# A change to a kernel

A Trainium2 kernel in raw Bass. Each change is traced through the code before it is run; then its result is given, and at the end why.

## The inputs

From the reference program:

~~~python
D_MODEL = 1024
BATCH = 1
SEQ = 256
DEPTH = 1
GRID_W = 64
SSM_HEADS = 16
SSM_HEAD_DIM = 64
SSM_INNER = SSM_HEADS * SSM_HEAD_DIM
SSM_GROUPS = 2
SSM_STATE = 128
SSM_CONV = 5
SSM_CHUNK = 128
CONV_CH = SSM_INNER + 2 * SSM_GROUPS * SSM_STATE
ATTN_HEADS = 8
ATTN_KV_HEADS = 2
ATTN_HEAD_DIM = 128
ATTN_Q_WIDTH = ATTN_HEADS * ATTN_HEAD_DIM
ATTN_KV_WIDTH = ATTN_KV_HEADS * ATTN_HEAD_DIM
ATTN_Q_BLOCK = 128
ROPE_THETA = 10000.0
ROPE_AXIS_DIM = ATTN_HEAD_DIM // 2
N_BRANCHES = 2
Z_END = SSM_INNER
XBC_END = Z_END + CONV_CH
DTF_END = XBC_END + SSM_HEADS
DTB_END = DTF_END + SSM_HEADS
Q_END = DTB_END + ATTN_Q_WIDTH
K_END = Q_END + ATTN_KV_WIDTH
V_END = K_END + ATTN_KV_WIDTH
IN_COLS = V_END + N_BRANCHES * D_MODEL
SPLITS = [Z_END, XBC_END, DTF_END, DTB_END, Q_END, K_END, V_END]
N_EXPERTS = 32
TOP_K = 4
D_EXPERT = D_MODEL
SWIGLU_LIMIT = 7.0
SWIGLU_ALPHA = 1.702
MOE_BLOCK = 128
NORM_EPS = 1e-6
kernel_name = "hybrid_ssd_axial_gqa_moe_encoder"
~~~

The reference program's inputs, by name, type and shape:

~~~text
x: float32 [1, 256, 1024]
g_mix: float32 [1, 1024]
w_in: float32 [1, 1024, 6176]
conv_w: float32 [1, 5, 1536]
conv_b: float32 [1, 1536]
dt_bias_f: float32 [1, 16]
dt_bias_b: float32 [1, 16]
a_log_f: float32 [1, 16]
a_log_b: float32 [1, 16]
d_skip: float32 [1, 16]
g_ssm: float32 [1, 1024]
q_norm_g: float32 [1, 128]
k_norm_g: float32 [1, 128]
w_br_ssm: float32 [1, 1024, 1024]
w_br_attn: float32 [1, 1024, 1024]
w_out: float32 [1, 1024, 1024]
g_ffn: float32 [1, 1024]
w_router: float32 [1, 1024, 32]
b_router: float32 [1, 32]
w_mlp1: float32 [1, 32, 1024, 2048]
b_mlp1: float32 [1, 32, 2048]
w_mlp2: float32 [1, 32, 1024, 1024]
b_mlp2: float32 [1, 32, 1024]
g_final: float32 [1024]
~~~

## The kernel

This version passes the check below. Parts that the changes do not touch are left out, as marked.

~~~python
# ... lines 1 to 3 stand in the diff
F32 = mybir.dt.float32
I32 = mybir.dt.int32
ALU = mybir.AluOpType
ACT = mybir.ActivationFunctionType
AXX = mybir.AxisListType.X
P = 128
D = 1024
SEQ = 256
TT = SEQ // P
KD = D // P
# ... lines 14 to 21 left out
AD = 128
# ... lines 23 to 26 left out
NE = 32
TOPK = 4
DE = D
LIMIT = 7.0
ALPHA = 1.702
EPS = 1e-6
CAP = 64
NPASS = SEQ // CAP
NEG = -1e30
# ... lines 36 to 44 stand in the diff
N_ROWS = R_CW + CONV * XBC_TILES
C_ID, C_LE, C_GE, C_ONE, C_NEGF, C_ZERO, C_NEGB = (P * i for i in range(7))
# ... lines 47 to 53 stand in the diff
    c = np.zeros((P, N_CONST), np.float32)
    c[:, C_ID:C_ID + P] = r[:, None] == r[None, :]
    c[:, C_LE:C_LE + P] = r[:, None] <= r[None, :]
    c[:, C_GE:C_GE + P] = r[:, None] >= r[None, :]
    c[:, C_ONE:C_ONE + P] = 1.0
# ... lines 59 to 64 stand in the diff
    for axis, pos in enumerate((tok // 64, tok % 64)):
        ang = (pos.astype(np.float32)[:, None] * inv).astype(np.float32)
        cos, sin = np.cos(ang).astype(np.float32), np.sin(ang).astype(np.float32)
# ... lines 68 to 71 left out
                c[:, C_SIN + o:C_SIN + o + half] = sign * sin[t * P:(t + 1) * P]
    return c
def encoder_layer(nc, x, g_mix, w_in, conv_w, conv_b, dt_bias_f, dt_bias_b, a_log_f, a_log_b, d_skip,
# ... lines 75 to 87 stand in the diff
        siluz = over[:, 7168:9216].rearrange("p (m l) -> p m l", m=KD)
        b1raw = over[0:NE, 7168:9216]
        qk = over[:, 9216:11776].rearrange("p (t n) -> p t n", t=TT)
        kT = over[:, 11776:12288].rearrange("p (h l) -> p h l", h=KVH)
# ... lines 92 to 97 stand in the diff
        dskr = sb("dskr", [8, 2])
        dske = sb("dske", [8, P])
        b1T = sb("b1T", [P, NE, 16])
# ... lines 101 to 112 left out
        arena = sb("arena", [P, 10000])
# ... lines 114 to 119 left out
        probT = arena[:, 7680:8192].rearrange("p (i q) -> p i q", i=TT)
        ropeb = arena[:, 3584:4096].rearrange("p (t n) -> p t n", t=TT)
        xp = arena[:, 8192:9232].rearrange("p (b m l) -> p b m l", b=2, m=2)
# ... lines 123 to 146 stand in the diff
        over_i = sb("over_i", [P, 1], I32)
        ident = cst[:, C_ID:C_ID + P]
        m_le = cst[:, C_LE:C_LE + P]
# ... lines 150 to 156 stand in the diff
        gfin_in = sem("gfin_in"); out_done = sem("out_done")
        act_step = sem("act_step"); dve_step = sem("dve_step"); pool_step = sem("pool_step")
        moe_dve_step = sem("moe_dve_step")
        dsk_ready = sem("dsk_ready"); prm_ready = sem("prm_ready"); prm_taken = sem("prm_taken")
        xsq_ready = sem("xsq_ready"); xr_ready = sem("xr_ready"); h_ready = sem("h_ready")
        hT_psum = sem("hT_psum"); hT_ready = sem("hT_ready")
        unit_taken = sem("unit_taken")
        xp_ready = sem("xp_ready"); conv_done = sem("conv_done"); silu_done = sem("silu_done")
        dt_psum = sem("dt_psum"); dt_in = sem("dt_in"); dt_exp = sem("dt_exp"); a_ready = sem("a_ready")
        acs_psum = sem("acs_psum"); acsN_ready = sem("acsN_ready"); acsT_psum = sem("acsT_psum")
        acsT_ready = sem("acsT_ready")
        xN_psum = sem("xN_psum"); xN_ready = sem("xN_ready"); cb_psum = sem("cb_psum"); cb_ready = sem("cb_ready")
        qsq_ready = sem("qsq_ready"); qr_ready = sem("qr_ready"); roped_ready = sem("roped_ready")
        qT_psum = sem("qT_psum"); qT_ready = sem("qT_ready")
        seg_psum = sem("seg_psum"); seg_masked = sem("seg_masked"); seg_exp = sem("seg_exp"); g_ready = sem("g_ready")
        sc_psum = sem("sc_psum"); sc_max = sem("sc_max"); sc_exp = sem("sc_exp"); prob_ready = sem("prob_ready")
        probT_psum = sem("probT_psum"); probT_ready = sem("probT_ready")
        o_psum = sem("o_psum"); o_ready = sem("o_ready")
        y_psum = sem("y_psum"); yz_ready = sem("yz_ready"); ysq_ready = sem("ysq_ready"); ysq_added = sem("ysq_added")
        yg_ready = sem("yg_ready")
        gate_ready = sem("gate_ready")
        ssq_psum = sem("ssq_psum"); ssq_ready = sem("ssq_ready"); rB_ready = sem("rB_ready")
        mix_ready = sem("mix_ready"); x1sq_ready = sem("x1sq_ready")
        x1r_ready = sem("x1r_ready"); h2_ready = sem("h2_ready"); h2T_psum = sem("h2T_psum"); h2T_ready = sem("h2T_ready")
# ... lines 181 to 202 stand in the diff
            if n < U_Z:
                return cols(w_in[0], XBC0 + n * UW)
            if n < U_K:
# ... lines 206 to 219 left out
        w1v = w_mlp1[0].rearrange("e (k p) n -> e p k n", p=P)
        w2v = w_mlp2[0].rearrange("e (k p) n -> e p k n", p=P)
        def k_view(s):
            return ring[:, s, :].rearrange("p (k n) -> p k n", k=KD)
        def chain(eng, semaphore, base=0):
            n = [0]
            def link(ins):
                n[0] += 1
                ins.then_inc(semaphore, 1)
                eng.wait_ge(semaphore, base + n[0])
            link.count = n
            return link
        block = ctx.enter_context(nc.Block())
        @block.sync
        def _(sp):
# ... lines 235 to 241 stand in the diff
                    k = 2 * (q - KD)
                    src = w2v[bass.ds(e, 1), :, k:k + 2, :].rearrange("a p k n -> (a p) k n")
                dst = ring[:, s, :] if q < KD else ring[:, s, :].rearrange("p (k n) -> p k n", k=2)
                sp.dma_start(dst, src).then_inc(slot_full[s], 16)
            for n in range(N_MIX):
# ... lines 247 to 264 stand in the diff
            sp.dma_start(out[0, P:SEQ, :], hN[:, 1, :]).then_inc(out_done, 16)
            sp.wait_ge(out_done, 32)
        @block.tensor
        def _(pe):
# ... lines 269 to 272 left out
            nc.tensor.transpose(bank[6][:, N_ROWS:N_ROWS + 8], dske[:, :], ident[0:8, 0:8]).then_inc(prm_ready, 1)
# ... lines 274 to 278 left out
            def to_T(ready, psum_sem):
# ... lines 280 to 442 left out
            for t in range(TT):
                for hf in range(2):
                    nc.tensor.matmul(bank[2 + 2 * t + hf][:, :], wT[:, t * P:(t + 1) * P], b2s[:, hf * 512:(hf + 1) * 512],
                                     start=True, stop=True).then_inc(b2_psum, 1)
# ... lines 447 to 517 stand in the diff
            act.dma_start(xres[:, :, :], x[0].rearrange("(t p) d -> p t d", p=P)).then_inc(x_in, 16)
            act.dma_start(cst[:, :], consts).then_inc(c_in, 16)
            for r, src in ((R_GMIX, g_mix[0].rearrange("(k p) -> k p", p=P)), (R_GSSM, g_ssm[0].rearrange("(k p) -> k p", p=P)),
                           (R_GFFN, g_ffn[0].rearrange("(k p) -> k p", p=P)), (R_CB, conv_b[0].rearrange("(k p) -> k p", p=P)),
                           (R_CW, conv_w[0].rearrange("j (k p) -> (j k) p", p=P))):
                act.dma_start(prm[r:r + src.shape[0], :], src).then_inc(row_in, 16)
# ... lines 524 to 526 left out
            at = 0
            for v in (dt_bias_f, dt_bias_b, a_log_f, a_log_b, b_router, k_norm_g, q_norm_g):
                act.dma_start(vec[:, at:at + v.shape[1]], v[0].partition_broadcast(P)).then_inc(vec_in, 16)
# ... lines 530 to 573 left out
            def qT_copy(v):
                act.wait_ge(qT_psum, v + 1)
                dst = kT if v == 0 else qT[:, 2 * v - 2:2 * v, :]
# ... lines 577 to 592 left out
            def score_exps(h):
# ... lines 594 to 596 left out
                for t in range(TT):
                    last = nc.scalar.activation(prob[:, t, :], bank[4][:, t * 256:(t + 1) * 256], ACT.Exp,
                                                bias=stat[:, 12 + t:13 + t], scale=float(AD) ** -0.5,
# ... lines 600 to 603 left out
            for g in range(8):
                act.wait_ge(unit_done, U_G + g + 1)
                nc.scalar.activation(sig[:, 2 * g:2 * g + 2, :], bank[(U_G + g) % 2][:, :].rearrange("p (m l) -> p m l", m=2),
                                     ACT.Exp, scale=-1.0).then_inc(unit_taken, 1)
# ... lines 608 to 610 left out
                nc.scalar.activation(probT[:, :, :], bank[5][:, :].rearrange("p (i q) -> p i q", i=TT), ACT.Copy).then_inc(probT_ready, 1)
# ... lines 612 to 615 left out
                nc.scalar.activation(qT[:, g, :], bank[6][:, 0:256], ACT.Copy).then_inc(o_ready, 1)
                act.wait_ge(yz_ready, 2 * g + 2)
                if g >= 1:
                    act.wait_ge(ysq_added, g)
                nc.scalar.activation(sqb, xbcT[:, g, :], ACT.Square).then_inc(ysq_ready, 1)
                nc.scalar.activation(xbcT[:, g, :], xbcT[:, g, :], ACT.Copy, scale=prmT[:, R_GSSM + g:R_GSSM + g + 1]).then_inc(yg_ready, 1)
# ... lines 622 to 653 stand in the diff
        def _(pool):
            link = chain(pool, pool_step)
            link(nc.gpsimd.memset(xp, 0.0))
# ... lines 657 to 664 left out
            rsqrt_mean(0, TT, D).then_inc(xr_ready, 1)
# ... lines 666 to 679 left out
        def _(dve):
# ... lines 681 to 695 left out
            for u in range(6):
                dve.wait_ge(unit_taken, U_XBC + u + 1)
                for j in range(CONV):
                    for mm in range(2):
                        m = 2 * u + mm
                        wcol = prmT[:, R_CW + j * XBC_TILES + m:R_CW + j * XBC_TILES + m + 1]
                        src = xp[:, u % 2, mm, j:j + SEQ]
# ... lines 703 to 727 left out
            def rope(v):
# ... lines 729 to 738 left out
                for t in range(TT):
                    cosv = cst[:, C_COS + t * AD:C_COS + (t + 1) * AD].unsqueeze(1).to_broadcast([P, 2, AD])
                    V.tensor_tensor(new[:, t], raw[:, t], cosv, ALU.mult)
                    for hf in range(2):
                        o = hf * 32
                        sn = cst[:, C_SIN + t * AD:C_SIN + (t + 1) * AD].rearrange("p (a c) -> p a c", a=2)[:, :, o:o + 32]
# ... lines 745 to 813 left out
            for u in range(4):
                n = U_BA + u
                dve.wait_ge(unit_done, n + 1)
                V.tensor_tensor(hT[:, 2 * u:2 * u + 2, :], bank[n % 2][:, :].rearrange("p (m l) -> p m l", m=2),
                                sig[:, KD + 2 * u:KD + 2 * u + 2, :], ALU.mult).then_inc(unit_taken, 1)
            dve.wait_ge(unit_taken, U_BS)
            dve.wait_ge(rB_ready, 1)
            for u in range(4):
                n = U_BS + u
                dve.wait_ge(unit_done, n + 1)
                s = sig[:, 2 * u:2 * u + 2, :]
                link(V.tensor_tensor(s, s, rB.unsqueeze(1).to_broadcast([P, 2, SEQ]), ALU.mult))
# ... lines 826 to 840 stand in the diff
            for t in range(TT):
                last = V.max(top8[:, t, :], lgt[:, t, :])
            link(last)
            V.tensor_scalar(stat[:, 26:28], top8[:, :, 0:1].rearrange("p t a -> p (t a)"), -1.0, None, ALU.mult)
            for t in range(TT):
                v4 = top8[:, t, TOPK - 1:TOPK]
                V.tensor_scalar(msk[:, t, :], lgt[:, t, :], v4, None, ALU.is_gt)
# ... lines 848 to 853 stand in the diff
                last = V.tensor_tensor_scan(eqc[:, t, :], eqm[:, t, :], eqm[:, t, :], 0.0, ALU.add, ALU.bypass)
            link(last)
# ... lines 856 to 858 left out
            V.tensor_tensor(msk, msk, eqm, ALU.add).then_inc(w_ready, 1)
# ... lines 860 to 868 left out
            link(V.memset(rankm[:, :, :], -1.0))
            link(V.tensor_tensor(rankm[:, :, 0:NE], bank[7][:, 0:2 * NE].rearrange("p (t e) -> p t e", t=TT), msk, ALU.mult))
# ... lines 871 to 923 stand in the diff
                V.scalar_tensor_tensor(hN[:, t, :], xres[:, t, :], stat[:, 30 + t:31 + t], gfin, ALU.mult, ALU.mult).then_inc(fin_ready, 1)
_INS = ["x", "g_mix", "w_in", "conv_w", "conv_b", "dt_bias_f", "dt_bias_b", "a_log_f", "a_log_b", "d_skip",
# ... lines 926 to 946 left out
~~~

## The check

Each version is built for the chip and then run in the instruction-level simulator with its race detector on. The run must end, and the outputs must be finite and agree with the reference within bounds. A version can fail by a data race, a semaphore race, a deadlock, NaN or inf, wrong values, a read of memory that it has not written, or a refusal by the build. The simulator fills memory that was never written with NaN and refuses most reads of bytes that still belong to an earlier tile. The race detector takes semaphore waits and drains, with what follows from them, as order. Queue order serves between TensorE's matmuls and transposes, except in the row-tile case below; on another engine it does not order a compute instruction's write after an earlier compute instruction's read, whatever the distance. It also counts as data races, when nothing orders them, two engines on one PSUM bank and 32-partition quadrant, reads included; two matmuls from different row tiles of one tiling mode into one bank and quadrant; and two Pool instructions in which different Q7 cores both read or both write the same 16 partitions, the cores being counted from each operand's start partition. A wait on an engine's compute instruction covers its earlier compute instructions. Most reads of SBUF or PSUM bytes last written under another tensor's name are refused, padding included.

## Change 1, to the kernel above

~~~diff
--- before.py
+++ after.py
@@ -1,3 +1,4 @@
+import math
 import concourse.bass as bass
 from concourse import mybir
 from contextlib import ExitStack
@@ -36,9 +37,15 @@
 UW = 256
 UNIT = KD * UW
 RING_MIX = 10
-RING = 16
+RING = 8
 EXP_UNITS = 12
 BODY = 4
+NSPLIT = 4
+DIRECT = (3, 9)
+SPLIT = tuple(q for q in range(EXP_UNITS) if q not in DIRECT)
+SPE = len(SPLIT)
+BF16 = mybir.dt.bfloat16
+F32R = mybir.dt.float32r
 U_XBC, U_Z, U_K, U_Q, U_V, U_G, U_BA, U_BS, U_O = 0, 6, 10, 11, 15, 16, 24, 28, 32
 N_MIX = 36
 R_GMIX, R_GSSM, R_GFFN, R_CB, R_CW = 0, 8, 16, 24, 36
@@ -47,7 +54,9 @@
 C_IOTA = 7 * P
 C_COS = C_IOTA + CAP
 C_SIN = C_COS + TT * AD
-N_CONST = C_SIN + TT * AD
+C_SUM = C_SIN + TT * AD
+N_CONST = C_SUM + CAP
+SLAB = 212000
 def shape_constants():
     import numpy as np
     r = np.arange(P)
@@ -59,6 +68,7 @@
     c[:, C_NEGF:C_NEGF + P] = np.where(r[:, None] > r[None, :], NEG, 0.0)
     c[:, C_NEGB:C_NEGB + P] = np.where(r[:, None] < r[None, :], NEG, 0.0)
     c[:, C_IOTA:C_IOTA + CAP] = np.arange(CAP)[None, :]
+    c[:, C_SUM:C_SUM + CAP] = (r[:, None] % CAP) == np.arange(CAP)[None, :]
     half = AD // 4
     inv = np.float32(10000.0) ** (-np.arange(0, AD // 2, 2, dtype=np.float32) / np.float32(AD // 2))
     tok = np.arange(SEQ)
@@ -75,13 +85,24 @@
                   g_ssm, q_norm_g, k_norm_g, w_br_ssm, w_br_attn, w_out, g_ffn, w_router, b_router,
                   w_mlp1, b_mlp1, w_mlp2, b_mlp2, g_final, consts, out):
     with ExitStack() as ctx:
-        def sb(name, shape, dt=F32):
-            return ctx.enter_context(nc.sbuf_tensor(name, shape, dt))
+        base = -(-nc.sbuf_base // 32) * 32
+        ctx.enter_context(nc.sbuf_tensor("slab", [P, (SLAB + 32) // 4], F32))
+        top = [base]
+        place_of = {}
+        def sb(name, shape, dt=F32, at=None):
+            size = int(math.prod(shape[1:])) * mybir.dt.size(dt)
+            off = top[0] if at is None else at
+            place_of[name] = off
+            if at is None:
+                top[0] += -(-size // 32) * 32
+                assert top[0] <= base + SLAB
+            return nc.alloc_sbuf_tensor_at(name, shape, dt, offset=off)
         def sem(name):
             return ctx.enter_context(nc.semaphore(name))
         bank = [ctx.enter_context(nc.psum_tensor(f"bank{i}", [P, 512], F32)) for i in range(8)]
-        ring = sb("ring", [P, RING, UNIT])
-        over = ring[:, RING_MIX:RING, :].rearrange("p a b -> p (a b)")
+        ring = sb("ring", [P, RING_MIX, UNIT])
+        over = sb("over", [P, 12288])
+        split = sb("split", [P, NSPLIT, 2, UNIT], F32R, at=place_of["ring"] + RING * UNIT * 4)
         sig = over[:, 0:4096].rearrange("p (m l) -> p m l", m=16)
         roped = over[:, 0:2560].rearrange("p (t n) -> p t n", t=TT)
         xbcT = over[:, 4096:7168].rearrange("p (m l) -> p m l", m=XBC_TILES)
@@ -92,6 +113,9 @@
         xres = sb("xres", [P, TT, D])
         hN = sb("hN", [P, TT, D])
         hT = sb("hT", [P, KD, SEQ])
+        xs = sb("xs", [P, KD, P], F32R, at=place_of["hN"])
+        as_ = sb("as", [P, KD, P], F32R, at=place_of["hN"] + KD * P * 4)
+        hb3 = sb("hb3", [P, TT, D], BF16, at=place_of["hT"])
         cst = sb("cst", [P, N_CONST])
         prm = sb("prm", [P, P])
         prmT = sb("prmT", [P, N_ROWS + 8])
@@ -123,24 +147,27 @@
         sqacc = arena[:, 9232:9488]
         sqb = arena[:, 9488:9744]
         rB = arena[:, 9744:10000]
-        slotP = arena[:, 0:256].rearrange("p (b t s) -> p b t s", b=2, t=TT)
-        slotW = arena[:, 256:768].rearrange("p (b t e s) -> p b t e s", b=2, t=TT, e=2)
-        xT = arena[:, 768:1792].rearrange("p (b k s) -> p b k s", b=2, k=KD)
-        ga = arena[:, 1792:2304]
-        ub = arena[:, 2304:2816]
-        sg = arena[:, 2816:3328]
-        actT = arena[:, 3328:4352].rearrange("p (b k s) -> p b k s", b=2, k=KD)
-        yTs = arena[:, 4352:5376].rearrange("p (k e s) -> p k e s", k=KD, e=2)
-        ys = arena[:, 5376:6400]
-        slotWT = arena[:, 7696:7952]
-        gfin = arena[:, 6400:7424]
-        b2s = arena[0:NE, 5376:6400]
-        wT = arena[0:NE, 7952:8208]
-        msk = arena[:, 7424:7488].rearrange("p (t e) -> p t e", t=TT)
-        lgt = arena[:, 7488:7552].rearrange("p (t e) -> p t e", t=TT)
-        top8 = arena[:, 7552:7568].rearrange("p (t e) -> p t e", t=TT)
-        eqm = arena[:, 7568:7632].rearrange("p (t e) -> p t e", t=TT)
-        eqc = arena[:, 7632:7696].rearrange("p (t e) -> p t e", t=TT)
+        slotW = arena[:, 0:512].rearrange("p (b t s) -> p b t s", b=2, t=TT)
+        x32 = arena[:, 512:1024].rearrange("p (k s) -> p k s", k=KD)
+        ga = arena[:, 1024:1536]
+        ub = arena[:, 1536:2048]
+        act32 = ub.rearrange("p (k s) -> p k s", k=KD)
+        wT = arena[0:NE, 1024:1280]
+        sg = arena[:, 2048:2560]
+        hs = arena[:, 2560:4608]
+        ysb = arena[:, 4608:5632]
+        b2s = arena[0:NE, 4608:5632]
+        slotWT = arena[:, 5632:5888]
+        gfin = arena[:, 5888:6912]
+        msk = arena[:, 6912:6976].rearrange("p (t e) -> p t e", t=TT)
+        lgt = arena[:, 6976:7040].rearrange("p (t e) -> p t e", t=TT)
+        top8 = arena[:, 7040:7056].rearrange("p (t e) -> p t e", t=TT)
+        eqm = arena[:, 7056:7120].rearrange("p (t e) -> p t e", t=TT)
+        eqc = arena[:, 7120:7184].rearrange("p (t e) -> p t e", t=TT)
+        hb1 = sb("hb1", [P, TT, D], BF16, at=place_of["arena"] + 4 * 7184)
+        hb2 = sb("hb2", [P, TT, D], BF16, at=place_of["arena"] + 4 * (7184 + 1024))
+        hb = (hb1, hb2, hb3)
+        slotP = sb("slotP", [P, 2, TT, CAP], BF16, at=place_of["arena"] + 4 * (7184 + 2048))
         rankm = sb("rankm", [P, TT, NE + 1])
         wtok = sb("wtok", [P, TT, NE + 1])
         cnt = sb("cnt", [P, 2])
@@ -150,7 +177,8 @@
         m_ge = cst[:, C_GE:C_GE + P]
         ones = cst[:, C_ONE:C_ONE + P]
         iota = cst[:, C_IOTA:C_IOTA + CAP]
-        slot_full = [sem(f"slot_full{i}") for i in range(RING)]
+        sum_id = cst[:, C_SUM:C_SUM + CAP]
+        slot_full = [sem(f"slot_full{i}") for i in range(RING_MIX)]
         unit_done = sem("unit_done")
         c_in = sem("c_in"); x_in = sem("x_in"); row_in = sem("row_in"); b1_in = sem("b1_in")
         vec_in = sem("vec_in"); dsk_in = sem("dsk_in"); wdt_in = sem("wdt_in"); late_in = sem("late_in")
@@ -181,22 +209,34 @@
         lg_psum = sem("lg_psum"); lmax_ready = sem("lmax_ready"); lexp_ready = sem("lexp_ready")
         w_ready = sem("w_ready"); wT_psum = sem("wT_psum"); wT_ready = sem("wT_ready")
         b2_psum = sem("b2_psum"); route_ready = sem("route_ready")
-        p_ready = sem("p_ready"); x_psum = sem("x_psum"); xT_ready = sem("xT_ready")
+        p_ready = sem("p_ready"); x_psum = sem("x_psum"); xs_ready = sem("xs_ready")
         ga_ready = sem("ga_ready"); sg_ready = sem("sg_ready"); actT_ready = sem("actT_ready")
-        yTs_ready = sem("yTs_ready"); pw_psum = sem("pw_psum"); pw_ready = sem("pw_ready")
-        yt_psum = sem("yt_psum"); ys_ready = sem("ys_ready"); c_psum = sem("c_psum"); c_added = sem("c_added")
-        fsq_ready = sem("fsq_ready"); fr_ready = sem("fr_ready"); fin_ready = sem("fin_ready")
+        hi_ready = sem("hi_ready"); lo_ready = sem("lo_ready"); hs_ready = sem("hs_ready"); t_psum = sem("t_psum"); pw_psum = sem("pw_psum"); pw_ready = sem("pw_ready")
+        hb_ready = sem("hb_ready"); res_ready = sem("res_ready"); ys_ready = sem("ys_ready"); c_psum = sem("c_psum"); c_added = sem("c_added")
+        over_full = sem("over_full"); over_place = sem("over_place"); over_x = sem("over_x"); over_xr = sem("over_xr")
+        over_h = sem("over_h"); over_ga = sem("over_ga"); over_sg = sem("over_sg"); over_act = sem("over_act")
+        over_y = sem("over_y"); over_ys = sem("over_ys"); over_c = sem("over_c"); over_added = sem("over_added")
+        over_step = sem("over_step")
+        fsq_ready = sem("fsq_ready"); fr_ready = sem("fr_ready"); fin_ready = sem("fin_ready"); sum_done = sem("sum_done")
         def mix_slot(n):
             return n % RING_MIX
-        def moe_slot(j):
-            return (j + N_MIX) % RING_MIX if j < RING_MIX else j
+        def moe_slot(u):
+            return (u + 6) % RING
         def mix_full(eng, n):
             eng.wait_ge(slot_full[mix_slot(n)], 16 * (n // RING_MIX + 1))
         def mix_loads(s):
             return len([n for n in range(N_MIX) if mix_slot(n) == s])
         def moe_full(eng, i, u):
-            s = moe_slot(u % RING)
+            s = moe_slot(u)
             eng.wait_ge(slot_full[s], 16 * (mix_loads(s) + u // RING + 1) + i * (16 * BODY * EXP_UNITS // RING))
+        def unit_used(eng, i, u):
+            eng.wait_ge(unit_done, i * (BODY * EXP_UNITS) + (N_MIX + u + 1))
+        def split_at(c, n):
+            return c * EXP_UNITS + SPLIT[n], c * SPE + n
+        def buffer_free(eng, i, c, n):
+            r = c * SPE + n - NSPLIT
+            c0, n0 = r // SPE, r % SPE
+            unit_used(eng, i, c0 * EXP_UNITS + SPLIT[n0])
         def cols(w, c0):
             return w.rearrange("(k p) n -> p k n", p=P)[:, :, c0:c0 + UW]
         def mix_src(n):
@@ -235,7 +275,7 @@
             def load_moe(i, u):
                 e = i * BODY + u // EXP_UNITS
                 q = u % EXP_UNITS
-                s = moe_slot(u % RING)
+                s = moe_slot(u)
                 if q < KD:
                     src = w1v[bass.ds(e, 1), :, q, :].rearrange("a p n -> (a p) n")
                 else:
@@ -247,18 +287,44 @@
                 if n >= RING_MIX:
                     sp.wait_ge(unit_done, n - RING_MIX + 1)
                 sp.dma_start(k_view(mix_slot(n)), mix_src(n)).then_inc(slot_full[mix_slot(n)], 16)
+            def slot_free(i, u):
+                v = u - RING
+                c, q = v // EXP_UNITS, v % EXP_UNITS
+                if q in DIRECT:
+                    unit_used(sp, i, v)
+                else:
+                    sp.wait_ge(lo_ready, i * (BODY * SPE) + (c * SPE + SPLIT.index(q) + 1))
             for u in range(BODY * EXP_UNITS):
-                if u < RING_MIX:
-                    sp.wait_ge(unit_done, N_MIX - RING_MIX + u + 1)
-                elif u == RING_MIX:
-                    sp.wait_ge(mix_ready, 4)
-                elif u >= RING:
-                    sp.wait_ge(unit_done, N_MIX + u - RING + 1)
+                if u < RING:
+                    last_mix = max(n for n in range(N_MIX) if mix_slot(n) == moe_slot(u))
+                    sp.wait_ge(unit_done, last_mix + 1)
+                else:
+                    slot_free(0, u)
                 load_moe(0, u)
             with sp.Fori(1, NE // BODY) as i:
                 for u in range(BODY * EXP_UNITS):
-                    sp.wait_ge(unit_done, i * (BODY * EXP_UNITS) + (N_MIX + u - RING + 1))
+                    slot_free(i, u)
                     load_moe(i, u)
+            sp.wait_ge(route_ready, 1)
+            again = sp.value_load(over_i[0:1, 0:1], min_val=0, max_val=1)
+            with sp.If(again > 0):
+                with sp.Fori(0, NE) as e:
+                    for r in range(NPASS - 1):
+                        for q in range(EXP_UNITS):
+                            if q == 0 and r == 0:
+                                sp.wait_ge(over_y, e * (NPASS - 1) + 1)
+                            elif q == 0:
+                                sp.wait_ge(over_y, e * (NPASS - 1) + (r + 1))
+                            if q == KD:
+                                sp.wait_ge(over_h, e * (NPASS - 1) + (r + 1))
+                            if q < KD:
+                                src = w1v[bass.ds(e, 1), :, q, :].rearrange("a p n -> (a p) n")
+                                dst = ring[:, q, :]
+                            else:
+                                k = 2 * (q - KD)
+                                src = w2v[bass.ds(e, 1), :, k:k + 2, :].rearrange("a p k n -> (a p) k n")
+                                dst = ring[:, q - KD, :].rearrange("p (k n) -> p k n", k=2)
+                            sp.dma_start(dst, src).then_inc(over_full, 16)
             sp.wait_ge(fin_ready, 1)
             sp.dma_start(out[0, 0:P, :], hN[:, 0, :]).then_inc(out_done, 16)
             sp.wait_ge(fin_ready, 2)
@@ -447,71 +513,115 @@
             def gather(par):
                 for k in range(KD):
                     for t in range(TT):
-                        last = nc.tensor.matmul(bank[2][:, k * CAP:(k + 1) * CAP], hN[:, t, k * P:(k + 1) * P],
-                                                slotP[:, par, t, :], start=(k == 0 and t == 0),
-                                                stop=(k == KD - 1 and t == TT - 1), skip_group_check=True)
-                last.then_inc(x_psum, 1)
-            def mlp1(par, k, w):
-                for m in range(16):
-                    last = nc.tensor.matmul(bank[m // 8][:, (m % 8) * CAP:(m % 8 + 1) * CAP], w[:, m * P:(m + 1) * P],
-                                            xT[:, par, k, :], start=(k == 0 and m % 8 == 0),
-                                            stop=(k == KD - 1 and m % 8 == 7), skip_group_check=True)
+                        for part in (2, 1, 0):
+                            last = nc.tensor.matmul(bank[6][:, k * CAP:(k + 1) * CAP], hb[part][:, t, k * P:(k + 1) * P],
+                                                    slotP[:, par, t, :], start=(t == 0 and part == 2),
+                                                    stop=(t == TT - 1 and part == 0))
                 return last
-            def mlp2(par, k, w):
-                for m in range(KD):
-                    last = nc.tensor.matmul(bank[3][:, m * CAP:(m + 1) * CAP], w[:, m * P:(m + 1) * P],
-                                            actT[:, par, k, :], start=(k == 0 and m == 0),
-                                            stop=(k == KD - 1 and m == KD - 1), skip_group_check=True)
+            def slot_transposes(par):
+                for t in range(TT):
+                    last = nc.tensor.transpose(bank[7][:, t * P:(t + 1) * P], slotW[:, par, t, :], ident)
                 return last
-            def slot_transposes(pb):
-                for t in range(TT):
-                    last = nc.tensor.transpose(bank[7][:, t * P:(t + 1) * P],
-                                               slotW[:, pb, t, :, :].rearrange("p e s -> p (e s)"), ident)
-                last.then_inc(pw_psum, 1)
-            def y_transposes():
-                for k in range(KD):
-                    last = nc.tensor.transpose(bank[4 + k // 4][:, (k % 4) * P:(k % 4 + 1) * P],
-                                               yTs[:, k, :, :].rearrange("p e s -> p (e s)"), ident)
-                last.then_inc(yt_psum, 1)
-            def combine(q):
-                nc.tensor.matmul(bank[6 + q % 2][:, :], slotWT[:, (q // 2) * P:(q // 2 + 1) * P],
-                                 ys[:, (q % 2) * 512:(q % 2 + 1) * 512], start=True, stop=True).then_inc(c_psum, 1)
+            def combine(q, rows):
+                return nc.tensor.matmul(bank[q][:, :], slotWT[0:rows, (q // 2) * P:(q // 2 + 1) * P],
+                                        ysb[0:rows, (q % 2) * 512:(q % 2 + 1) * 512], start=True, stop=True)
+            def layer_unit(i, c, q, tokens, tokens32, banks, first, last_k):
+                u = c * EXP_UNITS + q
+                nb = len(banks)
+                tiles = UNIT // (512 * nb)
+                k0 = q if tiles == 1 else 2 * (q - KD)
+                if q in DIRECT:
+                    moe_full(pe, i, u)
+                    w = ring[:, moe_slot(u), :]
+                    for a in range(tiles):
+                        for n, b in enumerate(banks):
+                            o = (a * nb + n) * 512
+                            last = nc.tensor.matmul(bank[b][0:CAP, :], tokens32[:, k0 + a, :], w[:, o:o + 512],
+                                                    start=False, stop=False, skip_group_check=True)
+                else:
+                    _, sn = split_at(c, SPLIT.index(q))
+                    for part, ready in ((0, hi_ready), (1, lo_ready)):
+                        pe.wait_ge(ready, i * (BODY * SPE) + (sn + 1))
+                        for a in range(tiles):
+                            for n, b in enumerate(banks):
+                                o = (a * nb + n) * 512
+                                last = nc.tensor.matmul(
+                                    bank[b][:, :], tokens[:, k0 + a, :], split[:, sn % NSPLIT, part, o:o + 512],
+                                    start=(q == first and a == 0 and part == 0),
+                                    stop=(q == last_k and a == tiles - 1 and part == 1), skip_group_check=True)
+                last.then_inc(unit_done, 1)
+            def sum_transposed(n):
+                for m in range(4 * n, 4 * n + 4):
+                    last = nc.tensor.matmul(bank[4 + m // 8][:, (m % 8) * CAP:(m % 8 + 1) * CAP], hs[:, m * P:(m + 1) * P],
+                                            sum_id, start=True, stop=True)
+                return last
+            def expert(i, c, final):
+                e = i * BODY + c
+                pe.wait_ge(xs_ready, e + 1)
+                pe.wait_ge(c_added, e * 4 + 1)
+                for q in range(KD):
+                    layer_unit(i, c, q, xs, x32, (0, 1, 2, 3), 0, KD - 1)
+                if not final:
+                    pe.wait_ge(p_ready, e + 2)
+                    gather((c + 1) % 2).then_inc(x_psum, 1)
+                for n in range(4):
+                    pe.wait_ge(hs_ready, e * 4 + (n + 1))
+                    last = sum_transposed(n)
+                last.then_inc(t_psum, 1)
+                pe.wait_ge(ys_ready, e + 1)
+                for q in range(4):
+                    last = combine(q, P)
+                last.then_inc(c_psum, 1)
+                slot_transposes(c % 2).then_inc(pw_psum, 1)
+                pe.wait_ge(actT_ready, e + 1)
+                for q in range(KD, EXP_UNITS):
+                    layer_unit(i, c, q, as_, act32, (4, 5), KD, EXP_UNITS - 1)
             pe.wait_ge(p_ready, 1)
+            pe.wait_ge(hb_ready, 4)
+            gather(0).then_inc(x_psum, 1)
+            with pe.Fori(0, NE // BODY - 1) as i:
+                for c in range(BODY):
+                    expert(i, c, False)
+            for c in range(BODY):
+                expert(NE // BODY - 1, c, c == BODY - 1)
+            pe.wait_ge(ys_ready, 1 + NE)
+            pe.wait_ge(pw_ready, NE)
+            pe.wait_ge(c_added, 4 * NE + 1)
+            for q in range(4):
+                last = combine(q, P)
+            last.then_inc(c_psum, 1)
             pe.wait_ge(route_ready, 1)
-            gather(0)
-            with pe.Fori(0, NE // BODY) as i:
-                for c in range(BODY):
-                    e = i * BODY + c
-                    par = c % 2
-                    pe.wait_ge(xT_ready, e + 1)
-                    for k in range(KD):
-                        u = c * EXP_UNITS + k
-                        moe_full(pe, i, u)
-                        last = mlp1(par, k, ring[:, moe_slot(u % RING), :])
-                        last.then_inc(unit_done, 1)
-                    pe.wait_ge(p_ready, e + 2)
-                    gather((c + 1) % 2)
-                    pe.wait_ge(actT_ready, e + 1)
-                    if par == 1:
-                        pe.wait_ge(yTs_ready, e)
-                    for kk in range(4):
-                        u = c * EXP_UNITS + KD + kk
-                        moe_full(pe, i, u)
-                        w = ring[:, moe_slot(u % RING), :].rearrange("p (k n) -> p k n", k=2)
-                        mlp2(par, 2 * kk, w[:, 0, :])
-                        last = mlp2(par, 2 * kk + 1, w[:, 1, :])
-                        last.then_inc(unit_done, 1)
-                    if par == 1:
-                        pair = i * 2 + c // 2
-                        slot_transposes(c // 2)
-                        pe.wait_ge(yTs_ready, e + 1)
-                        y_transposes()
-                        pe.wait_ge(pw_ready, pair + 1)
-                        pe.wait_ge(ys_ready, pair + 1)
+            again = pe.value_load(over_i[0:1, 0:1], min_val=0, max_val=1)
+            with pe.If(again > 0):
+                pe.wait_ge(c_added, 4 * NE + 5)
+                nc.tensor.transpose(bank[7][:, 0:P], slotW[:, 0, 0, :], ident).then_inc(over_y, 1)
+                with pe.Fori(0, NE) as e:
+                    for r in range(NPASS - 1):
+                        n = e * (NPASS - 1) + (r + 1)
+                        pe.wait_ge(over_place, n)
+                        gather(0)
+                        slot_transposes(0).then_inc(over_x, 1)
+                        pe.wait_ge(over_xr, n)
+                        pe.wait_ge(over_full, n * (16 * EXP_UNITS) - 16 * (EXP_UNITS - KD))
+                        for k in range(KD):
+                            for m in range(16):
+                                last = nc.tensor.matmul(bank[4 + m // 8][:, (m % 8) * CAP:(m % 8 + 1) * CAP],
+                                                        ring[:, k, m * P:(m + 1) * P], x32[:, k, :],
+                                                        start=(k == 0 and m % 8 == 0), stop=(k == KD - 1 and m % 8 == 7),
+                                                        skip_group_check=True)
+                        last.then_inc(over_h, 1)
+                        pe.wait_ge(over_act, n)
+                        pe.wait_ge(over_full, n * (16 * EXP_UNITS))
+                        for k in range(KD):
+                            for hf in range(2):
+                                o = (k % 2) * D + hf * 512
+                                last = nc.tensor.matmul(bank[hf][0:CAP, :], act32[:, k, :], ring[:, k // 2, o:o + 512],
+                                                        start=(k == 0), stop=(k == KD - 1))
+                        last.then_inc(over_y, 1)
+                        pe.wait_ge(over_ys, n)
                         for q in range(4):
-                            if q >= 2:
-                                pe.wait_ge(c_added, pair * 4 + q - 1)
-                            combine(q)
+                            last = combine(q, CAP)
+                        last.then_inc(over_c, 1)
         @block.scalar
         def _(act):
             link = chain(act, act_step)
@@ -622,32 +732,76 @@
             act.dma_start(b2s, b_mlp2[0]).then_inc(late_in, 16)
             act.wait_ge(ssq_psum, 1)
             nc.scalar.activation(rB, bank[7][:, 256:512], ACT.Copy, bias=EPS, scale=1.0 / D).then_inc(ssq_ready, 1)
+            def hi_split(i, c, n):
+                u, sn = split_at(c, n)
+                moe_full(act, i, u)
+                nc.scalar.activation(split[:, sn % NSPLIT, 0, :], ring[:, moe_slot(u), :], ACT.Copy).then_inc(hi_ready, 1)
+            act.wait_ge(unit_done, U_O)
+            act.wait_ge(mix_ready, 4)
+            for n in range(NSPLIT):
+                hi_split(0, 0, n)
             act.wait_ge(unit_taken, N_MIX)
             for t in range(TT):
                 nc.scalar.activation(hN[:, t, :], xres[:, t, :], ACT.Square, accum_out=stat[:, 20 + t:21 + t]).then_inc(x1sq_ready, 1)
+            act.wait_ge(h2_ready, 2)
+            nc.scalar.activation(hb1[:, :, :], hN[:, :, :], ACT.Copy).then_inc(hb_ready, 1)
+            act.wait_ge(res_ready, 1)
+            nc.scalar.activation(hb2[:, :, :], hs, ACT.Copy).then_inc(hb_ready, 1)
             act.wait_ge(lmax_ready, 1)
             for t in range(TT):
                 last = nc.scalar.activation(lgt[:, t, :], lgt[:, t, :], ACT.Exp, bias=stat[:, 26 + t:27 + t])
             last.then_inc(lexp_ready, 1)
+            act.wait_ge(res_ready, 2)
             act.wait_ge(wT_psum, 1)
             nc.scalar.activation(wT[:, :], bank[0][0:NE, 0:SEQ], ACT.Copy).then_inc(wT_ready, 1)
             act.wait_ge(wT_ready, 1)
             act.dma_start(gfin, g_final.partition_broadcast(P)).then_inc(gfin_in, 16)
-            with act.Fori(0, NE // BODY) as i:
+            act.wait_ge(b2_psum, 4)
+            nc.scalar.activation(hb3[:, :, :], hs, ACT.Copy).then_inc(hb_ready, 1)
+            def expert(i, c, final):
+                e = i * BODY + c
+                for n in range(NSPLIT, SPE):
+                    buffer_free(act, i, c, n)
+                    hi_split(i, c, n)
+                unit_used(act, i, c * EXP_UNITS + KD - 1)
+                for n in range(4):
+                    nc.scalar.activation(hs[:, n * 512:(n + 1) * 512], bank[n][:, :], ACT.Copy).then_inc(hs_ready, 1)
+                if not final:
+                    buffer_free(act, i, c + 1, 0)
+                    hi_split(i, c + 1, 0)
+                act.wait_ge(ga_ready, e + 1)
+                nc.scalar.activation(sg, ga, ACT.Sigmoid, scale=ALPHA).then_inc(sg_ready, 1)
+                act.wait_ge(pw_psum, e + 1)
+                nc.scalar.activation(slotWT, bank[7][:, 0:256], ACT.Copy).then_inc(pw_ready, 1)
+                if not final:
+                    for n in (1, 2):
+                        buffer_free(act, i, c + 1, n)
+                        hi_split(i, c + 1, n)
+                unit_used(act, i, c * EXP_UNITS + EXP_UNITS - 1)
+                nc.scalar.activation(ysb[:, 0:512], bank[4][:, :], ACT.Copy)
+                nc.scalar.activation(ysb[:, 512:1024], bank[5][:, :], ACT.Copy).then_inc(ys_ready, 1)
+                if not final:
+                    buffer_free(act, i, c + 1, 3)
+                    hi_split(i, c + 1, 3)
+            with act.Fori(0, NE // BODY - 1) as i:
                 for c in range(BODY):
-                    e = i * BODY + c
-                    act.wait_ge(ga_ready, e + 1)
-                    nc.scalar.activation(sg, ga, ACT.Sigmoid, scale=ALPHA).then_inc(sg_ready, 1)
-                    act.wait_ge(unit_done, e * EXP_UNITS + (N_MIX + EXP_UNITS))
-                    nc.scalar.activation(yTs[:, :, c % 2, :], bank[3][:, :].rearrange("p (k s) -> p k s", k=KD), ACT.Copy).then_inc(yTs_ready, 1)
-                    if c % 2 == 1:
-                        pair = i * 2 + c // 2
-                        act.wait_ge(pw_psum, pair + 1)
-                        nc.scalar.activation(slotWT, bank[7][:, 0:256], ACT.Copy).then_inc(pw_ready, 1)
-                        act.wait_ge(yt_psum, pair + 1)
-                        nc.scalar.activation(ys[:, 0:512], bank[4][:, :], ACT.Copy)
-                        nc.scalar.activation(ys[:, 512:1024], bank[5][:, :], ACT.Copy).then_inc(ys_ready, 1)
-            act.wait_ge(c_added, 2 * NE)
+                    expert(i, c, False)
+            for c in range(BODY):
+                expert(NE // BODY - 1, c, c == BODY - 1)
+            act.wait_ge(route_ready, 1)
+            again = act.value_load(over_i[0:1, 0:1], min_val=0, max_val=1)
+            with act.If(again > 0):
+                with act.Fori(0, NE) as e:
+                    for r in range(NPASS - 1):
+                        n = e * (NPASS - 1) + (r + 1)
+                        act.wait_ge(over_x, n)
+                        nc.scalar.activation(slotWT, bank[7][:, 0:256], ACT.Copy)
+                        act.wait_ge(over_ga, n)
+                        nc.scalar.activation(sg, ga, ACT.Sigmoid, scale=ALPHA).then_inc(over_sg, 1)
+                        act.wait_ge(over_y, n + 1)
+                        nc.scalar.activation(ysb[0:CAP, 0:512], bank[0][0:CAP, :], ACT.Copy)
+                        nc.scalar.activation(ysb[0:CAP, 512:1024], bank[1][0:CAP, :], ACT.Copy).then_inc(over_ys, 1)
+            act.wait_ge(sum_done, 1)
             for t in range(TT):
                 nc.scalar.activation(hN[:, t, :], xres[:, t, :], ACT.Square, accum_out=stat[:, 30 + t:31 + t]).then_inc(fsq_ready, 1)
         @block.gpsimd
@@ -826,15 +980,24 @@
                 V.tensor_tensor(s, s, bank[n % 2][:, :].rearrange("p (m l) -> p m l", m=2), ALU.mult).then_inc(unit_taken, 1)
                 dve.wait_ge(unit_taken, n + 1)
                 V.tensor_tensor(hT[:, 2 * u:2 * u + 2, :], hT[:, 2 * u:2 * u + 2, :], s, ALU.add).then_inc(mix_ready, 1)
+            def lo_split(i, c, n):
+                u, sn = split_at(c, n)
+                dve.wait_ge(hi_ready, i * (BODY * SPE) + (sn + 1))
+                V.tensor_tensor(split[:, sn % NSPLIT, 1, :], ring[:, moe_slot(u), :],
+                                split[:, sn % NSPLIT, 0, :].bitcast(F32), ALU.subtract).then_inc(lo_ready, 1)
             for u in range(4):
                 n = U_O + u
                 dve.wait_ge(unit_done, n + 1)
-                xs = xres[:, :, u * UW:(u + 1) * UW]
-                V.tensor_tensor(xs, xs, bank[n % 2][:, :].rearrange("p (t c) -> p t c", t=TT), ALU.add).then_inc(unit_taken, 1)
+                x_ = xres[:, :, u * UW:(u + 1) * UW]
+                V.tensor_tensor(x_, x_, bank[n % 2][:, :].rearrange("p (t c) -> p t c", t=TT), ALU.add).then_inc(unit_taken, 1)
+                lo_split(0, 0, u)
             dve.wait_ge(x1r_ready, 1)
             for t in range(TT):
                 V.tensor_scalar(hN[:, t, :], xres[:, t, :], stat[:, 20 + t:21 + t], None, ALU.mult).then_inc(h2_ready, 1)
             scaled_T(h2T_psum, h2T_ready, R_GFFN)
+            hs3 = hs.rearrange("p (t d) -> p t d", t=TT)
+            dve.wait_ge(hb_ready, 1)
+            V.tensor_tensor(hs3, hN[:, :, :], hb1[:, :, :], ALU.subtract).then_inc(res_ready, 1)
             dve.wait_ge(lg_psum, 1)
             link(V.tensor_tensor(lgt, bank[6][:, 0:64].rearrange("p (t e) -> p t e", t=TT),
                                  brt_b.unsqueeze(1).to_broadcast([P, TT, NE]), ALU.add))
@@ -848,6 +1011,8 @@
                 last = V.tensor_scalar(eqm[:, t, :], lgt[:, t, :], v4, None, ALU.is_equal)
             last.then_inc(lmax_ready, 1)
             dve.wait_ge(lmax_ready, 1)
+            dve.wait_ge(hb_ready, 2)
+            V.tensor_tensor(hs3, hs3, hb2[:, :, :], ALU.subtract).then_inc(res_ready, 1)
             link(V.tensor_reduce(stat[:, 28:30], msk, AXX, ALU.add))
             V.tensor_scalar(stat[:, 28:30], stat[:, 28:30], -1.0, float(TOPK), ALU.mult, ALU.add)
             for t in range(TT):
@@ -871,53 +1036,105 @@
             link(V.tensor_scalar(rankm[:, :, 0:NE], rankm[:, :, 0:NE], -1.0, None, ALU.add))
             link(V.tensor_reduce(cnt[:, 0:1], bank[7][:, 2 * NE:3 * NE], AXX, ALU.max))
             link(V.tensor_scalar(cnt[:, 1:2], cnt[:, 0:1], float(CAP), None, ALU.is_gt))
-            link(V.tensor_copy(over_i[:, :], cnt[:, 1:2]))
-            def place(e, c):
+            V.tensor_copy(over_i[:, :], cnt[:, 1:2]).then_inc(route_ready, 1)
+            V.memset(slotWT, 0.0)
+            def place(e, c, shift=0):
                 for t in range(TT):
                     rk = rankm[:, t, bass.ds(e, 1)]
+                    wk = wtok[:, t, bass.ds(e, 1)]
+                    if shift:
+                        link2(V.tensor_scalar(eqc[:, t, 0:1], rk, -float(shift), None, ALU.add))
+                        rk = eqc[:, t, 0:1]
                     V.tensor_scalar(slotP[:, c % 2, t, :], iota, rk, None, ALU.is_equal)
-                    last = V.tensor_scalar(slotW[:, c // 2 % 2, t, c % 2, :], iota, rk, wtok[:, t, bass.ds(e, 1)], ALU.is_equal, ALU.mult)
-                last.then_inc(p_ready, 1)
-            def expert_in(par):
-                V.tensor_tensor(xT[:, par, :, :], bank[2][:, :].rearrange("p (k s) -> p k s", k=KD),
-                                prmT[:, R_GFFN:R_GFFN + KD].unsqueeze(2).to_broadcast([P, KD, CAP]), ALU.mult).then_inc(xT_ready, 1)
+                    V.tensor_scalar(slotW[:, c % 2, t, 0:CAP], iota, rk, wk, ALU.is_equal, ALU.mult)
+                    last = V.tensor_scalar(slotW[:, c % 2, t, CAP:P], iota, rk, wk, ALU.is_equal, ALU.mult)
+                return last
+            def tokens_in():
+                return V.tensor_tensor(x32, bank[6][:, :].rearrange("p (k s) -> p k s", k=KD),
+                                       prmT[:, R_GFFN:R_GFFN + KD].unsqueeze(2).to_broadcast([P, KD, CAP]), ALU.mult)
+            def hi_lo(step, src, dst):
+                step(V.tensor_copy(dst[:, :, 0:CAP], src))
+                return V.tensor_tensor(dst[:, :, CAP:P], src, dst[:, :, 0:CAP].bitcast(F32), ALU.subtract)
+            def gate_up(step, e, ga_sem):
+                bias = b1T[:, bass.ds(e, 1), :].rearrange("p a m -> p (a m)")
+                V.tensor_tensor(ga.rearrange("p (m s) -> p m s", m=KD), bank[4][:, :].rearrange("p (m s) -> p m s", m=KD),
+                                bias[:, 0:KD].unsqueeze(2).to_broadcast([P, KD, CAP]), ALU.add)
+                step(V.tensor_tensor(ub.rearrange("p (m s) -> p m s", m=KD), bank[5][:, :].rearrange("p (m s) -> p m s", m=KD),
+                                     bias[:, KD:2 * KD].unsqueeze(2).to_broadcast([P, KD, CAP]), ALU.add))
+                V.tensor_scalar(ga, ga, LIMIT, None, ALU.min).then_inc(ga_sem, 1)
+                step(V.tensor_scalar(ub, ub, LIMIT, -LIMIT, ALU.min, ALU.max))
+                step(V.scalar_tensor_tensor(ub, ub, 1.0, ga, ALU.add, ALU.mult))
             for q in range(4):
                 dve.wait_ge(b2_psum, q + 1)
-                xs = xres[:, q // 2, (q % 2) * 512:(q % 2 + 1) * 512]
-                last = V.tensor_tensor(xs, xs, bank[2 + q][:, :], ALU.add)
-            last.then_inc(route_ready, 1)
+                x_ = xres[:, q // 2, (q % 2) * 512:(q % 2 + 1) * 512]
+                last = V.tensor_tensor(x_, x_, bank[2 + q][:, :], ALU.add)
+            last.then_inc(c_added, 1)
+            dve.wait_ge(c_added, 1)
+            V.memset(ysb, 0.0).then_inc(ys_ready, 1)
+            place(0, 0).then_inc(p_ready, 1)
+            dve.wait_ge(x_psum, 1)
+            link(tokens_in())
+            hi_lo(link, x32, xs).then_inc(xs_ready, 1)
+            def expert(i, c, final):
+                e = i * BODY + c
+                step = chain(dve, moe_dve_step, e * LINKS - (2 if final else 0))
+                if not final:
+                    place(e + 1, c + 1).then_inc(p_ready, 1)
+                for n in range(NSPLIT, SPE):
+                    lo_split(i, c, n)
+                if not final:
+                    dve.wait_ge(x_psum, e + 2)
+                    step(tokens_in())
+                    hi_lo(step, x32, xs).then_inc(xs_ready, 1)
+                else:
+                    step.count[0] = 2
+                dve.wait_ge(t_psum, e + 1)
+                gate_up(step, e, ga_ready)
+                dve.wait_ge(sg_ready, e + 1)
+                step(V.tensor_tensor(ub, ub, sg, ALU.mult))
+                hi_lo(step, act32, as_).then_inc(actT_ready, 1)
+                if not final:
+                    lo_split(i, c + 1, 0)
+                dve.wait_ge(c_psum, e + 1)
+                add_sums(c_added)
+                if not final:
+                    for n in range(1, NSPLIT):
+                        lo_split(i, c + 1, n)
+                assert step.count[0] == LINKS
+            def add_sums(added):
+                for q in range(4):
+                    x_ = xres[:, q // 2, (q % 2) * 512:(q % 2 + 1) * 512]
+                    V.tensor_tensor(x_, x_, bank[q][:, :], ALU.add).then_inc(added, 1)
+            LINKS = 7
+            with dve.Fori(0, NE // BODY - 1) as i:
+                for c in range(BODY):
+                    expert(i, c, False)
+            for c in range(BODY - 1):
+                expert(NE // BODY - 1, c, False)
+            expert(NE // BODY - 1, BODY - 1, True)
+            dve.wait_ge(c_psum, NE + 1)
+            add_sums(c_added)
+            dve.wait_ge(c_added, 4 * NE + 5)
+            OSTEPS = TT + 3
             dve.wait_ge(route_ready, 1)
-            place(0, 0)
-            dve.wait_ge(x_psum, 1)
-            expert_in(0)
-            LINKS = 3 * BODY
-            with dve.Fori(0, NE // BODY) as i:
-                step = chain(dve, moe_dve_step, i * LINKS)
-                for c in range(BODY):
-                    e = i * BODY + c
-                    par = c % 2
-                    V_b1 = b1T[:, bass.ds(e, 1), :].rearrange("p a m -> p (a m)")
-                    place(e + 1, c + 1)
-                    dve.wait_ge(unit_done, e * EXP_UNITS + (N_MIX + KD))
-                    V.tensor_tensor(ga.rearrange("p (m s) -> p m s", m=KD), bank[0][:, :].rearrange("p (m s) -> p m s", m=KD),
-                                    V_b1[:, 0:KD].unsqueeze(2).to_broadcast([P, KD, CAP]), ALU.add)
-                    step(V.tensor_tensor(ub.rearrange("p (m s) -> p m s", m=KD), bank[1][:, :].rearrange("p (m s) -> p m s", m=KD),
-                                         V_b1[:, KD:2 * KD].unsqueeze(2).to_broadcast([P, KD, CAP]), ALU.add))
-                    V.tensor_scalar(ga, ga, LIMIT, None, ALU.min).then_inc(ga_ready, 1)
-                    step(V.tensor_scalar(ub, ub, LIMIT, -LIMIT, ALU.min, ALU.max))
-                    dve.wait_ge(ga_ready, e + 1)
-                    step(V.scalar_tensor_tensor(ub, ub, 1.0, ga, ALU.add, ALU.mult))
-                    dve.wait_ge(sg_ready, e + 1)
-                    V.tensor_tensor(actT[:, par, :, :].rearrange("p k s -> p (k s)"), ub, sg, ALU.mult).then_inc(actT_ready, 1)
-                    dve.wait_ge(x_psum, e + 2)
-                    expert_in((c + 1) % 2)
-                    if par == 1:
-                        pair = i * 2 + c // 2
-                        for q in range(4):
-                            dve.wait_ge(c_psum, pair * 4 + q + 1)
-                            xs = xres[:, q // 2, (q % 2) * 512:(q % 2 + 1) * 512]
-                            V.tensor_tensor(xs, xs, bank[6 + q % 2][:, :], ALU.add).then_inc(c_added, 1)
-                assert step.count[0] == LINKS
+            again = dve.value_load(over_i[0:1, 0:1], min_val=0, max_val=1)
+            with dve.If(again > 0):
+                with dve.Fori(0, NE) as e:
+                    for r in range(NPASS - 1):
+                        n = e * (NPASS - 1) + (r + 1)
+                        link2 = chain(dve, over_step, e * (OSTEPS * (NPASS - 1)) + r * OSTEPS)
+                        place(e, 0, (r + 1) * CAP).then_inc(over_place, 1)
+                        dve.wait_ge(over_x, n)
+                        tokens_in().then_inc(over_xr, 1)
+                        dve.wait_ge(over_h, n)
+                        gate_up(link2, e, over_ga)
+                        dve.wait_ge(over_sg, n)
+                        V.tensor_tensor(ub, ub, sg, ALU.mult).then_inc(over_act, 1)
+                        dve.wait_ge(over_c, n)
+                        add_sums(over_added)
+                        dve.wait_ge(over_added, n * 4)
+                        assert link2.count[0] == OSTEPS
+            V.tensor_copy(cnt[:, 0:1], cnt[:, 0:1]).then_inc(sum_done, 1)
             dve.wait_ge(fr_ready, 1)
             dve.wait_ge(gfin_in, 16)
             for t in range(TT):
~~~

### Trace

1. The diff, hunk by hunk.
 - Imports and constants: `math`; `RING` 16 to 8, `NSPLIT = 4`, `DIRECT = (3, 9)`, so `SPLIT` has 10 entries and `SPE` is 10; `C_SUM` adds 64 columns to `cst`; `SLAB = 212000`.
 - Allocation: one slab with tensors placed at offsets; `ring` of 10 slots, separate `over`, `split` laid over ring slots 8 and 9 plus `over`; `xs`/`as_` over `hN`, `hb3` over `hT`.
 - Arena map: new places for `slotW`, `x32`, `ga`, `ub`, `hs`, `ysb`, `slotWT`, `gfin`, router tiles; `hb1`, `hb2`, `slotP` in bf16.
 - Semaphores: `hi_ready`, `lo_ready`, `hb_ready`, `res_ready`, `hs_ready`, `t_psum`, the `over_*` set, `sum_done`; helpers for slots and buffers.
 - Sync: new slot waits, and a conditional overflow loop.
 - Tensor: gather in three bf16 parts into bank 6, split MLP in banks 0-5, transposes in bank 7, combine in banks 0-3.
 - Scalar: hi splits, `hb1`/`hb2`/`hb3` copies, evacuations, overflow branch.
 - Vector: lo splits, residuals, placement, token splits, sums, overflow branch.

2. Space and overlays. Old `ring` was 16 x 8192 = 131072 bytes; new `ring` is 81920 and `over` 49152, together 131072. The other printed growth is `cst`, 256 bytes. `split` starts 65536 bytes into `ring` and takes 4 x 2 x 8192 = 65536, ending exactly where `over` ends. `xs` and `as_` are 4096 bytes each, filling the 8192 of `hN`. In the arena `hb1` covers words 7184 to 8208, `hb2` 8208 to 9232, `slotP` 9232 to 9360, all below 10000. The full total depends on lines left out, and growth is small.

3. Do moe loads land on live mix slots? `moe_slot(u)` is (u+6)%8: u=0 uses slot 6, whose last mix unit is 26, so the wait is 27; u=2 uses slot 0, last unit 30, wait 31; u=7 uses slot 5, unit 35, wait 36. `moe_full` for u=0 waits 16*(3+0+1) = 64, and slot 6 has had mix units 6, 16, 26 plus this load. Each slot gets 48/8 = 6 loads per body, 96 increments, matching the `i` term. The counts agree.

4. Can the first hi splits overwrite live mix data? Buffer 0 lies on ring slots 8 and 9, whose last units are 28 and 29. Scalar has `act.wait_ge(unit_done, U_O)` with U_O = 32, so both are done; `act.wait_ge(mix_ready, 4)` covers the last Vector reads of `sig`. The waits precede the four `hi_split(0, 0, n)`, which closes this for the printed users.

5. Does the interleaving in the U_O loop lock? `lo_split(0, 0, 3)` needs unit 4, whose load waits for `unit_done` 33. Vector only reaches it after `unit_done` 36, and each `unit_taken` is incremented before that trip's `lo_split`. Mix progress never waits on it.

6. Slot reuse: u=8 frees slot 6 after v=0 through `lo_ready` 1; u=11 has v=3, in `DIRECT`, and waits `unit_done` 40. Lo split follows hi split by `hi_ready`, so both readers of the slot have finished. PE reads a split buffer after `lo_ready`, and `buffer_free` for n=4 waits the unit of n=0, `unit_done` 37. These close.

7. Three-part split of `hN`. Scalar, after `h2_ready` 2, writes `hb1` and does `.then_inc(hb_ready, 1)`: value 1. Vector waits 1, writes `hs3` = hN - hb1, increments `res_ready` to 1. Scalar waits for that, copies `hs` to `hb2`, `.then_inc(hb_ready, 1)`: value 2. Vector waits 2, subtracts, `res_ready` becomes 2. Scalar waits 2, later waits `b2_psum` 4 and copies `hs` to `hb3`, `.then_inc(hb_ready, 1)`: value 3. The data hand-offs are ordered, and `hb3` over `hT` follows PE work that had `hT` as operand.

8. Who consumes the finished parts? PE runs `pe.wait_ge(p_ready, 1)` and then `pe.wait_ge(hb_ready, 4)` before `gather(0)`. Is there a fourth increment? The semaphore is declared in this diff, so an unchanged left-out line cannot name it. In the added lines it appears as the declaration, the PE wait, the Vector waits for 1 and 2, and the three Scalar increments. None of the three sits in a loop: each activation covers `[:, :, :]`, both token tiles in one instruction. The final value is 3, and the wait for 4 cannot be met.

9. What stands behind it? PE never issues `gather(0)`, so `x_psum` stays 0. Vector does `place(0, 0)` and stops at `dve.wait_ge(x_psum, 1)`, so `xs_ready` never rises. Scalar enters `expert(0, 0, False)` with n=4: `buffer_free` wants `unit_done` 37, while it stays at 36, the mix units. Sync has u=8 to 10 free through `lo_ready` 1 to 3, but u=11 waits `unit_done` 40 and stalls. All four stand still, on every schedule.

10. Does anything earlier stop the build or the run? bf16 `hb` meets bf16 `slotP`; F32R tokens meet F32R split weights; direct units pair F32 with F32. Outputs are whole-bank or 64-column pieces of at most 2 KiB, fp32. GpSimd gets no new PSUM operand. The early `b2s` DMA now lands in arena words 4608 to 5632; the mix users of those words are partly in lines left out, so this remains open.

11. Later places, briefly. A direct unit has `start=False` and follows q=0 or q=8, which opened the banks over all 128 rows, so it adds to rows 0 to 63, as the Trainium skill's PSUM page describes for set written bits. `sum_id` adds row r and row r+64. `c_added` begins at 1 from the b2 sums, and `c_added` >= 4e+1 at expert e fits that. `LINKS` is 7: tokens 1, hi 1, gate_up 3, product 1, act hi 1. Chain counts agree.

12. Weighing: the possible race in step 10 rests on unseen lines, whereas step 8 is a plain count, three increments against a wait of four, met at the first gather regardless of timing or data. The forecast is that the run stops with PE waiting on `hb_ready`.

Verdict before the run: it deadlocks (chance of passing: 2 in 100).

### Result

The version deadlocked.

~~~text
DeadlockException: Deadlock detected!
simulate(): machine quiescent with 45 timeline(s) still parked — deadlock:
  core 0 I-170: parked on SemWait { wait: SyncWait { sync_type: semaphore, id: 110, ant_name: Some("unit_done"), wait_mode: sem_ge_imm, wait_value: Some(40), wait_reg: None }, receive_overhead_ns: 0 }
  core 0 I-1795: parked on SemWait { wait: SyncWait { sync_type: semaphore, id: 201, ant_name: Some("hb_ready"), wait_mode: sem_ge_imm, wait_value: Some(4), wait_reg: None }, receive_overhead_ns: 29 }
~~~

## Trying a fix

Step 8 found this fault: I-1795 is the Tensor engine parked on `hb_ready` at 4, which three increments never reach. I-170, parked on `unit_done` at 40, is the load of u=11 from step 9. The wait must ask for 3.

~~~diff
--- before.py
+++ after.py
@@ -578,5 +578,5 @@
                     layer_unit(i, c, q, as_, act32, (4, 5), KD, EXP_UNITS - 1)
             pe.wait_ge(p_ready, 1)
-            pe.wait_ge(hb_ready, 4)
+            pe.wait_ge(hb_ready, 3)
             gather(0).then_inc(x_psum, 1)
             with pe.Fori(0, NE // BODY - 1) as i:
~~~

The third increment stands on the `hb3` copy, and a wait for it covers the two earlier Scalar copies, so `gather(0)` starts with all three parts written. The patch moves no memory and changes no increment. What remains is the expert loop and the overflow branch, which no run has got through, and the new place of `b2s`, which rests on left-out lines. The printed counts there agree, so a pass is likely. Chance of passing: 90 in 100.

The patched version passed the check.

The pass confirms that one changed threshold cures the deadlock, and that the expert loop then ends with values in bounds; the patched version was not run on a chip. The patch adds no order and gives up nothing of the change. Whether the overflow branch ran depends on the routing, which the result does not show. The doubt over `b2s` rested on left-out lines, as the forecast said.

## Why change 1 failed

The deciding rule comes from the code's count: a wait for at least a value is met only if the increments that can run before it add up to that value. Before the change, the gather read `hN` directly behind `p_ready` and `route_ready`, with no bf16 parts to count. A chip would hang too: the Trainium skill's page "Debugging Trainium Hangs" names an unsatisfiable semaphore wait as a usual cause. That was not run.

The trace in hindsight. The verdict was right. Steps 8 and 9 decided it, and both hold.

Three details are inexact. In step 5, "Mix progress never waits on it" holds only of `lo_split(0, 0, 3)`: the `unit_taken` of each later trip stands behind the `lo_split` of the trip before. That does not lock, since those splits need only loads and steps that come earlier. In step 6, PE reads the hi half of a split buffer after `hi_ready`, and waits for `lo_ready` only before the lo half. In step 10, "whole-bank or 64-column pieces" leaves out the transposes into bank 7, which write 128-column pieces, still within one bank.

Step 10's doubt over the early `b2s` DMA rested on left-out lines. The patched version keeps that placement and the check reported no race there, which settles it for the simulator only.

To carry over. When a change adds a semaphore or a wait, count the increments that can run before each wait, loops included, and compare that count with the threshold; a wait above it hangs on every schedule.
